# A change to a kernel

A Trainium2 kernel in raw Bass. Each change is traced through the code before it is run; then its result is given, and at the end why.

## The inputs

From the reference program:

~~~python
D_MODEL = 2048
BATCH = 1
SEQ = 256
DEPTH = 1
CTX_LEN = 256
GRID_W = 64
N_DELTA_HEADS = 8
HEAD_DIM = 128
D_DELTA = N_DELTA_HEADS * HEAD_DIM
D_CONV = D_MODEL - D_DELTA
SHORT_CONV_W = 5
CONFORMER_CONV_W = 31
CHUNK = 64
D_FF = -(-(8 * D_MODEL) // (3 * 256)) * 256
EPS = 1e-6
V_END = 3 * D_DELTA
STATE_END = V_END + 4 * N_DELTA_HEADS
Z_END = STATE_END + D_DELTA
D_IN = Z_END + 2 * D_CONV
kernel_name = "hybrid_deltanet_conformer_dit_layer"
_drawn_inputs = setup_inputs
def setup_inputs(seed: int = 0) -> dict:
    key = jax.random.key(seed)
    ks = jax.random.split(key, 24)
    f32 = jnp.float32
    nrm = lambda k, shape, s: jax.random.normal(k, shape, f32) * s
    gain = lambda k, shape: 1.0 + 0.02 * jax.random.normal(k, shape, f32)
    dt = jnp.exp(jax.random.uniform(ks[10], (DEPTH, 2, N_DELTA_HEADS), f32, math.log(1e-3), math.log(1e-1)))
    return {
        "x": nrm(ks[0], (BATCH, SEQ, D_MODEL), 1.0),
        "c": nrm(ks[1], (BATCH, D_MODEL), 1.0),
        "ctx": nrm(ks[2], (BATCH, CTX_LEN, D_MODEL), 1.0),
        "c_ctx": nrm(ks[3], (D_MODEL,), 1.0),
        "w_mod": nrm(ks[4], (DEPTH, D_MODEL, 6 * D_MODEL), 0.5 * D_MODEL ** -0.5),
        "b_mod": nrm(ks[5], (DEPTH, 6 * D_MODEL), 0.02),
        "mix_norm_pre": gain(ks[6], (DEPTH, D_MODEL)),
        "mix_norm_post": gain(ks[7], (DEPTH, D_MODEL)),
        "w_in": nrm(ks[8], (DEPTH, D_MODEL, D_IN), D_MODEL ** -0.5),
        "qkv_conv": nrm(ks[9], (DEPTH, SHORT_CONV_W, 3 * D_DELTA), SHORT_CONV_W ** -0.5),
        "a_log": jnp.log(jax.random.uniform(ks[11], (DEPTH, 2, N_DELTA_HEADS), f32, 1.0, 16.0)),
        "dt_bias": dt + jnp.log(-jnp.expm1(-dt)),
        "delta_out_norm": gain(ks[12], (DEPTH, HEAD_DIM)),
        "conf_dw": nrm(ks[13], (DEPTH, CONFORMER_CONV_W, D_CONV), CONFORMER_CONV_W ** -0.5),
        "conf_ln_w": gain(ks[14], (DEPTH, D_CONV)),
        "conf_ln_b": nrm(ks[15], (DEPTH, D_CONV), 0.02),
        "w_out": nrm(ks[16], (DEPTH, D_MODEL, D_MODEL), D_MODEL ** -0.5),
        "ffn_norm_pre": gain(ks[17], (DEPTH, D_MODEL)),
        "ffn_norm_post": gain(ks[18], (DEPTH, D_MODEL)),
        "w_gate": nrm(ks[19], (DEPTH, D_MODEL, D_FF), D_MODEL ** -0.5),
        "w_up": nrm(ks[20], (DEPTH, D_MODEL, D_FF), D_MODEL ** -0.5),
        "w_down": nrm(ks[21], (DEPTH, D_FF, D_MODEL), D_FF ** -0.5),
    }
def setup_inputs(seed=0):
    import zlib
    import numpy as np
    out = dict(_drawn_inputs(seed))
    spreads = {}
    factors = {'c_ctx': 3.967,
     'mix_norm_pre': 6.905,
     'mix_norm_post': 8.0,
     'delta_out_norm': 22.418,
     'conf_ln_w': 64.0,
     'conf_ln_b': 64.0,
     'ffn_norm_pre': 20.721,
     'ffn_norm_post': 33.372}
    for name, (base, spread) in spreads.items():
        noise = np.random.default_rng([zlib.crc32(name.encode()), seed]).standard_normal(out[name].shape)
        drawn = base * np.exp(spread * noise) if base else spread * noise
        out[name] = jnp.asarray(drawn.astype(out[name].dtype))
    for name, factor in factors.items():
        out[name] = (out[name] * factor).astype(out[name].dtype)
    return out
~~~

## The kernel

This version passes the check below. Parts that the changes do not touch are left out, as marked.

~~~python
from contextlib import ExitStack
import concourse.bass as bass
from concourse import mybir
F32 = mybir.dt.float32
F32R = mybir.dt.float32r
I32 = mybir.dt.int32
ALU = mybir.AluOpType
ACT = mybir.ActivationFunctionType
AX_X = mybir.AxisListType.X
ds = bass.ds
P = 128
D = 2048
KT = D // P
T = 256
NT = T // P
H = 8
NP = H // 2
ROW = 64
W5, W31 = 5, 31
DD = H * P
DC = D - DD
ST_END = 3 * DD + 4 * H
Z_END = ST_END + DD
DFF = 5632
FT = DFF // P
FC = DFF // 512
EPS = 1e-6
RING = 4
AHEAD = 2
UN = 1024
NDW = 15
LEVELS = 7
CTX, LAT, FFN = 0, 1, 2
VC_PRE1, VC_PRE2, VC_POST1, VC_POST2, VC_LNW, VC_LNB, VC_ON = 0, 16, 32, 48, 64, 72, 80
VC_MOD = 128
VC_C5 = 256
VC_C31 = 384
CU_COL = {"q": 0, "k": DD, "v": 2 * DD, "z": ST_END, "a": Z_END, "g": Z_END + DC}
CU_TILE = {"q": 0, "k": 8, "v": 16}
GATE_STEPS = ["bsig", "ny", "nex", "nln", "gg", "pref", "eall", "nbe"]
WINDOWS = [[("k", CTX, 0), ("v", CTX, 0)]] + [
    [("k", CTX, n), ("v", CTX, n), ("a", LAT, n - 1), ("g", LAT, n - 1)] for n in (1, 2, 3)] + [
    [("a", LAT, 3), ("g", LAT, 3), ("k", LAT, 0), ("v", LAT, 0), ("q", LAT, 0), ("z", LAT, 0)]] + [
    [("k", LAT, n), ("v", LAT, n), ("q", LAT, n), ("z", LAT, n)] for n in (1, 2, 3)]
CUS = [cu for w in WINDOWS for cu in w]
PAIRS = [(CTX, p) for p in range(NP)] + [(LAT, p) for p in range(NP)]
WO_FIRST = [(0, kg) for kg in range(4, 8)] + [(1, kg) for kg in range(4, 8)]
WO_REST = [(0, kg) for kg in range(4)] + [(1, kg) for kg in range(4)] + [
    (c, kg) for c in (2, 3) for kg in (4, 5, 6, 7, 0, 1, 2, 3)]
def delta_chunks(s, p):
    lat = s == LAT
    both = range(NT)
    ch = []
    for w in ("k", "q") if lat else ("k",):
        ch.append([("nsq", (s, w, p)), ("nrt", (s, w, p)), ("nrc", (s, w, p)), ("kn", (s, w, p))])
    ch.append([("kT", (s, p)), ("kTc", (s, p))])
    if lat:
        ch.append([("qT", (p, 0)), ("qTc", (p, 0)), ("qdec", (p, 1)), ("qT", (p, 1)), ("qTc", (p, 1)),
                   ("qdec", (p, 2)), ("qT", (p, 2)), ("qTc", (p, 2))])
    sums = [(s, p, t, k) for t in both for k in range(1 + lat)]
    ch[-1].append(("gm", sums[0]))
    for n, key in enumerate(sums):
        ch.append([("dec", key)])
        k = key[:3]
        if key[3] == lat:
            ch[-1].append(("kk", k))
        if n + 1 < len(sums):
            ch[-1].append(("gm", sums[n + 1]))
        if key[3] == lat:
            ch[-1] += [("edec", k), ("gk", k), ("mneg", k), ("mhi", k)]
            ch[-1] += ([("attn", k[1:])] if lat else []) + [("mk", (*k, 0))]
    ch.append([("z", (s, p, t, 0)) for t in both])
    ch.append([x for t in both for x in (("xadd", (s, p, t, 0)), ("yone", (s, p, t)), ("mk", (s, p, t, 1)))])
    for l in range(1, LEVELS):
        ch.append([("z", (s, p, t, l)) for t in both])
        ch.append([(k, (s, p, t, l)) for k in ("zc", "xy") for t in both] + [x for t in both for x in (
            ("xadd", (s, p, t, l)), ("yadd", (s, p, t, l)),
            ("mk", (s, p, t, l + 1)) if l + 1 < LEVELS else ("mlo", (s, p, t)))])
    ch.append([("nr", (s, p, t)) for t in both])
    ch.append([x for t in both for x in (("nrr", (s, p, t)), ("nx", (s, p, t)))])
    ch.append([("xf", (s, p, t)) for t in both])
    for i in range(NT):
        first, last = (not lat and i == 0), (lat and i == 1)
        ch.append([("vb", (s, p, i))] + ([] if last else [("kd", (s, p, i))]) + ([] if first else [("ks", (s, p, i))]))
        ch.append(([] if first else [("r", (s, p, i))]) + [("vn", (s, p, i))])
        ch.append([("vnc", (s, p, i))] + ([] if last else [("st", (s, p, i)), ("stc", (s, p, i))]))
    if lat:
        ch.append([("o", (p,)), ("oc", (p,)), ("osq", (p,)), ("ort", (p,)), ("orc", (p,)), ("on", (p,))])
        ch.append([("oT", (p,)), ("ym", (p,)), ("mix_hi", (p,)), ("mix_lo", (p,))])
    return ch
def norm_chunks():
    ch = [[("lnm", ()), ("cen", ())]]
    ch += [[("csq", (i,)), ("lnv", (i,)), ("lva", (i,))] for i in range(4)]
    ch += [[("lsd", ()), ("lnr", ()), ("lnn", ())]]
    ch += [[("lny", (i,)), ("mix_hi", (NP + i,)), ("mix_lo", (NP + i,))] for i in range(4)]
    return ch
def evacuation(cu):
    what, s, p = cu
    if what in "kvq":
        return [("tap2", cu), ("taps", cu), ("csilu", cu)], [("nat", cu), ("natc", cu)], []
    if what == "z":
        return [("zsilu", cu)], [], []
    if what == "a":
        return [], [], []
    return [("sg", (p,)), ("u", (p,))], [], [[("dw", (p, n))] for n in range(NDW)]
def turn_steps(s):
    return [(k, (s, kp)) for kp in range(8) for k in ("hf", "hhi", "hlo")]
def make_plan():
    plan = [("masks", ()), ("csil", ()), ("c4h", ()), ("c4l", ())]
    mr = [("mr", m, j) for m in range(16) for j in range(8)]
    def unit(u, halves=1, beside=lambda: None):
        plan.extend([("hi", (u,)), ("lo", (u,))])
        for half in range(halves):
            plan.append(("mm", (u, half)))
            beside()
    waiting = [[], 0]
    def place():
        plan.extend(waiting[0][waiting[1]])
        waiting[1] += 1
    def close():
        m = 16 if not mr else mr[0][1]
        if m and ("mcol", (m - 1,)) not in plan:
            plan.extend([("mcol", (m - 1,)), ("mcc", (m - 1,))])
    def gates(n):
        for _ in range(n):
            if mr:
                if mr[0][2] == 0:
                    close()
                key = mr.pop(0)[1:]
                plan.extend([("mtmp", key), ("macp", key)] if on_pool(key[0]) else [("macc", key)])
    turns = [(k, (s, kp)) for s in (CTX, LAT) for kp in range(8) for k in ("xT", "xTc")]
    for half in range(2):
        for j in range(KT):
# ... lines 134 to 146 left out
    assert not turns
    plan.extend([("modcol", ()), ("s1", ())])
    plan.extend(turn_steps(CTX))
    late = []
    for n, window in enumerate(WINDOWS):
        waiting[:] = [delta_chunks(*PAIRS[n - 1]) if n else [], 0]
        soon = []
        slots = len(window) * 8
        done = [0]
        def beside():
            done[0] += 1
            if soon and done[0] >= soon[0][0]:
                plan.extend(soon.pop(0)[1])
            while waiting[1] < len(waiting[0]) * (done[0] - 1) // (slots - 1):
                place()
            if late:
                plan.extend(late.pop(0))
        for k, cu in enumerate(window):
            for g in range(4):
                unit(("win", cu, g), 2, beside)
                gates(1)
                if (n, k) == (0, 0):
                    plan.extend(turn_steps(LAT)[6 * g:6 * g + 6])
            now, then, later = evacuation(cu)
            plan.extend(now)
            if then:
                soon.append((done[0] + 3, then))
            late += later
            if cu == ("g", LAT, 3):
                late += norm_chunks()
            if n == 0:
                unit(("ba", k))
                plan.extend([(x, (k,)) for x in GATE_STEPS])
        for _, steps in soon:
            plan.extend(steps)
        while waiting[1] < len(waiting[0]):
            place()
    assert not late
    waiting[:] = [delta_chunks(LAT, 3), 0]
    done = [0]
    def beside():
        done[0] += 1
        while waiting[1] < len(waiting[0]) * done[0] // (2 * len(WO_FIRST)):
            place()
    for c, kg in WO_FIRST:
        unit(("wo", c, kg), 2, beside)
    gates(len(mr))
    close()
    for q in range(4):
        plan.extend([("gdiag", (0, q)), ("gb", (0, q)), ("gbc", (0, q))])
    plan.append(("s2", ()))
    for c, kg in WO_REST:
# ... lines 199 to 205 left out
    plan.extend([(k, (t, c)) for t in range(NT) for c in range(4) for k in ("pn", "psq")])
    plan.extend([("psm", ()), ("xrt", (FFN,)), ("xrc", (FFN,)), ("xdg", ())])
    plan.extend([(k, (FFN, kp)) for kp in range(8) for k in ("xT", "fm", "fhi", "flo")])
    for q in range(4):
        plan.extend([("gdiag", (1, q)), ("gb", (1, q)), ("gbc", (1, q))])
    plan = splits_ahead(plan)
    ring = [key[0] if kind == "hi" else ("mr", *key) for kind, key in plan if kind in ("hi", "macc", "mtmp")]
    return plan, ring
def on_pool(m):
    return m % 2 == 0
def splits_ahead(plan):
    units = [key[0] for kind, key in plan if kind == "hi"]
    rest = [step for step in plan if step[0] not in ("hi", "lo")]
    moved, n = [], 0
    for kind, key in rest:
        if kind == "mm":
            first = units.index(key[0]) if key[1] == 0 else -1
            while n < len(units) and n <= first + AHEAD:
                moved += [("hi", (units[n],)), ("lo", (units[n],))]
                n += 1
        moved.append((kind, key))
    return moved
def released_by(kind, key):
    if kind == "xy":
        return None
    return {
        "vT": ("vTc", key), "modcol": ("s1", ()), "xT": ("fm" if key and key[0] == FFN else "xTc", key), "pref": ("eall", key), "nat": ("natc", key),
        "kT": ("kTc", key), "qT": ("qTc", key), "dec": ("edec", key[:3]), "kk": ("gk", key),
        "z": ("xadd" if key and key[-1] == 0 else "zc", key), "nr": ("nrr", key), "nx": ("xf", key),
        "ks": ("r", key), "vn": ("vnc", key), "st": ("stc", key), "o": ("oc", key), "oT": ("ym", key),
        "lnm": ("cen", ()), "lnv": ("lva", key), "mcol": ("mcc", key), "gb": ("gbc", key),
    }.get(kind)
def count_steps():
    plan, ring = make_plan()
    count, totals = {}, {}
    for kind, key in plan:
        assert (kind, key) not in count, (kind, key)
        totals[kind] = totals.get(kind, 0) + 1
        count[kind, key] = totals[kind]
    bank, before, reader = {}, {}, {}
    free = [(b, None) for b in range(4, 8)]
    for kind, key in plan:
# ... lines 248 to 256 left out
        if (kind, key) in reader:
# ... lines 258 to 260 left out
def layer(nc, x, cond, ctx, c_ctx, w_mod, b_mod, mix_norm_pre, mix_norm_post, w_in, qkv_conv, a_log, dt_bias,
          delta_out_norm, conf_dw, conf_ln_w, conf_ln_b, w_out, ffn_norm_pre, ffn_norm_post, w_gate, w_up,
          w_down, out):
    PLAN, RINGED, COUNT, TOTALS, BANK, BEFORE = count_steps()
    at_ring = {u: n for n, u in enumerate(RINGED)}
    UNITS = [u for u in RINGED if u[0] != "mr"]
    at_unit = {u: n for n, u in enumerate(UNITS)}
    es = ExitStack()
    with es:
        def alloc(stack):
            return lambda name, shape, dt=F32: stack.enter_context(nc.sbuf_tensor(name, [P, *shape], dt))
# ... lines 272 to 274 left out
        raw = sb("raw", [RING, UN])
# ... lines 276 to 278 left out
        ones = sb("ones", [P])
        vcol = sb("vcol", [632])
# ... lines 281 to 285 left out
        csil = sb("csil", [2, KT])
# ... lines 287 to 290 left out
        with ExitStack() as mixer:
# ... lines 292 to 306 left out
            ex = [mb(f"ex{s}", [3, 2, NT, H]) for s in (CTX, LAT)]
            nega = mb("nega", [16])
            dtb = mb("dtb", [16])
            macc = mb("macc", [512])
            macp = mb("macp", [512])
            with ExitStack() as start:
                st = alloc(start)
                xs = [st("xs_ctx", [NT, D]), st("xs_lat", [NT, D])]
# ... lines 315 to 351 left out
        PS = es.enter_context(nc.psum_tensor("PS", [P, 8, 512], F32))
        def sem(name):
            return es.enter_context(nc.semaphore(name))
        S = {kind: sem(f"s_{kind}") for kind in TOTALS}
        landed = [sem(f"landed{i}") for i in range(RING)]
# ... lines 357 to 360 left out
            sem(f"f_{n}") for n in ("mm", "sg", "an", "tr", "ah", "al", "sq", "yg", "rt", "rc", "out"))
        def need(eng, kind, *key):
            eng.wait_ge(S[kind], COUNT[kind, key])
        def bc(ap, axis, n):
            ap = ap.unsqueeze(axis)
            shape = list(ap.shape)
            shape[axis] = n
            return ap.to_broadcast(shape)
        def aux(eng, kind, key, part=None):
            use = (kind, key) if part is None else (kind, key, part)
            if BEFORE[use]:
                need(eng, BEFORE[use][0], *BEFORE[use][1])
            return BANK[use]
        def first_read(what):
            if what[0] == "ba":
                return [("bsig", what[1:]), ("ny", what[1:])]
            return {"a": [("u", what[2:])], "g": [("sg", what[2:])], "z": [("zsilu", what)]}.get(
                what[0], [("taps", what)])
# ... lines 379 to 388 left out
        def last_mm(u):
            return (u, 1) if u[0] in ("win", "wo") else (u, 0)
        def projection(eng, what):
            need(eng, "mm", *last_unit[what])
            return PS[:, proj_bank[what], :]
        def unit_size(u):
            return KT * 4 * H if u[0] == "ba" else UN
        def wide(u, n):
            return w_hi[:, at_unit[u] % RING, 0:n], w_lo[:, at_unit[u] % RING, 0:n]
# ... lines 398 to 418 left out
        def tile_of(d, i):
            return i if d == 0 else 1 - i
        R0, B0 = len(RINGED), TOTALS["hi"]
        NG = FC * 16
        ND = 4 * (FT // 2)
# ... lines 424 to 426 left out
        def _(sp):
            sp.dma_start(csil[:, CTX, :], c_ctx.rearrange("(p j) -> p j", j=KT)).then_inc(small_in["c"], 16)
            sp.dma_start(csil[:, LAT, :], cond[0].rearrange("(p j) -> p j", j=KT)).then_inc(small_in["c"], 16)
            for n, u in enumerate(RINGED):
                if n >= RING:
                    old = RINGED[n - RING]
                    if old[0] == "mr":
                        need(sp, "macp" if on_pool(old[1]) else "macc", *old[1:])
                    else:
                        need(sp, "hi", old)
                        need(sp, "lo", old)
                src = unit_source(u)
                dst = raw[:, n % RING, 0:unit_size(u)]
                if len(src.shape) == 3:
                    dst = dst.rearrange("p (a b) -> p a b", a=src.shape[1])
                sp.dma_start(dst, src).then_inc(landed[n % RING], 16)
                if n == 8:
                    for s, a in ((0, ctx), (1, x)):
                        sp.dma_start(xs[s][:, :, :], a[0].rearrange("(t p) n -> p t n", p=P)).then_inc(
                            small_in[f"x{s}"], 16)
            def gate_up(c, c16):
                for i in range(16):
                    sp.wait_ge(S["hi"], B0 - RING + 1 + i + c16)
                    sp.wait_ge(S["lo"], B0 - RING + 1 + i + c16)
                    src = w_gate_v if i < 8 else w_up_v
                    k = 2 * (i % 8)
                    cols = slice(c * 512, (c + 1) * 512) if isinstance(c, int) else ds(c * 512, 512)
                    sp.dma_start(raw[:, (R0 + i) % RING, :].rearrange("p (a b) -> p a b", a=2),
                                 src[:, k:k + 2, cols]).then_inc(landed[(R0 + i) % RING], 16)
# ... lines 456 to 458 left out
            for v in range(ND):
                U = NG + v
# ... lines 461 to 473 left out
        def _(pool):
            n_chain = [0]
            def link(ins):
                n_chain[0] += 1
                ins.then_inc(ch_pool, 1)
                pool.wait_ge(ch_pool, n_chain[0])
# ... lines 480 to 516 left out
            for kind, key in PLAN:
# ... lines 518 to 601 left out
                        ins = pool.tensor_tensor(kd[:, 2 * d:2 * d + 2, :], kvq["k"][:, par, tile_of(d, i), :, :],
                                                 bc(ex[s][:, 1, d, tile_of(d, i), 2 * p:2 * p + 2], 2, P), ALU.mult)
                    ins.then_inc(S[kind], 1)
                elif kind == "macp":
                    m, j = key
                    need(pool, "mtmp", *key)
                    a, b = (raw[:, at_ring["mr", m, j] % RING, 512 * k:512 * (k + 1)] for k in range(2))
                    if j == 0:
                        if m >= 2:
                            need(pool, "mcol", m - 2)
                        pool.tensor_tensor(macp[:, :], a, b, ALU.add).then_inc(S[kind], 1)
                    else:
                        need(pool, "macp", m, j - 1)
                        link(pool.tensor_tensor(macp[:, :], a, macp[:, :], ALU.add))
                        pool.tensor_tensor(macp[:, :], b, macp[:, :], ALU.add).then_inc(S[kind], 1)
                elif kind == "s2":
                    need(pool, "mix_lo", NP - 1)
                    pool.dma_start(x1[:, :, :], x_v).then_inc(x_again, 16)
        @block.scalar
        def _(act):
            def copy(out_ap, in_ap, kind):
                act.activation(out_ap, in_ap, ACT.Copy).then_inc(S[kind], 1)
            def gate_spread(w, q):
                need(act, "gb", w, q)
                if (w, q) == (1, 0):
                    need(act, "pn", 1, 3)
                copy(gw_all[:, 512 * q:512 * (q + 1)], PS[:, BANK["gb", (w, q)], :], "gbc")
            for kind, key in PLAN:
# ... lines 630 to 648 left out
                elif kind == "hi":
                    u, = key
                    n = at_ring[u]
                    act.wait_ge(landed[n % RING], 16 * (n // RING + 1))
                    if split_before[u]:
                        need(act, "mm", *last_mm(split_before[u]))
                    sz = unit_size(u)
                    copy(wide(u, sz)[0], raw[:, n % RING, 0:sz], kind)
                elif kind == "mtmp":
                    m, j = key
                    n = at_ring["mr", m, j]
                    act.wait_ge(landed[n % RING], 16 * (n // RING + 1))
                    need(act, "csil")
                    for k in range(2):
                        r = raw[:, n % RING, 512 * k:512 * (k + 1)]
                        ins = act.activation(r, r, ACT.Copy, scale=csil[:, LAT, 2 * j + k:2 * j + k + 1])
                    ins.then_inc(S[kind], 1)
                elif kind == "xsq":
                    s, t = key
                    act.wait_ge(small_in[f"x{s}"], 16)
# ... lines 669 to 731 left out
                    ins.then_inc(S[kind], 1)
                elif kind == "csilu":
                    n = conv_cus.index(key)
                    need(act, "taps", *key)
                    act.activation(sil[:, n % 2, :, :], sil[:, n % 2, :, :], ACT.Silu).then_inc(S[kind], 1)
                elif kind == "natc":
                    what, s, p = key
# ... lines 739 to 885 left out
            def split(n, land, mm_done):
                act.wait_ge(landed[(R0 + n) % RING], land)
                act.wait_ge(f_mm, mm_done)
                copy(w_hi[:, (B0 + n) % RING, :], raw[:, (R0 + n) % RING, :], "hi")
            def turned_hi(cs, c1):
                act.wait_ge(f_tr, c1)
                for t in range(NT):
                    act.activation(act_hi[:, cs, P * t:P * (t + 1)],
                                   PS[:, 4 + t, :].rearrange("p (a b) -> p a b", a=4), ACT.Copy).then_inc(f_ah, 1)
# ... lines 895 to 935 left out
        def _(dve):
            n_chain = [0]
            def step(ins, lag=0):
                n_chain[0] += 1
                ins.then_inc(ch_dve, 1)
                if n_chain[0] > lag:
                    dve.wait_ge(ch_dve, n_chain[0] - lag)
            def four(ap):
                return ap.rearrange("p (a b) -> p a b", a=4)
            def gate_diagonal(w, q):
                need(dve, "mcc", 15)
                need(dve, "mix_lo", NP - 1)
                if (w, q) != (0, 0):
                    need(dve, "gb", *((w, q - 1) if q else (0, 3)))
                for i in range(4):
                    g = (0, 3 * KT)[w] + 4 * q + i
                    v = (VC_POST1, VC_POST2)[w] + 4 * q + i
                    ins = dve.tensor_scalar(sgf[:, 0, P * i:P * (i + 1)], ident[:, :], modc[:, g:g + 1],
                                            vcol[:, v:v + 1], ALU.mult, ALU.mult)
                ins.then_inc(S["gdiag"], 1)
            for kind, key in PLAN:
# ... lines 957 to 1065 left out
                    step(dve.tensor_scalar(g["nbeta"][:, :, :, :], g["beta"][:, :, :, :], -1.0, None, ALU.mult))
                    dve.tensor_tensor(g["y0"][:, :, :, :], g["nbeta"][:, :, :, :], ex[s][:, 0, :, :, :],
                                      ALU.mult).then_inc(done, 1)
                elif kind == "taps":
                    n = conv_cus.index(key)
                    what, s, p = key
                    need(dve, "tap2", *key)
                    pr = projection(dve, key)
                    for tap in (0, 1, 3, 4):
                        off = tap - W5 // 2
                        a, b = max(0, -off), T - max(0, off)
                        for h in range(2):
                            col = VC_C5 + tap * 24 + CU_TILE[what] + 2 * p + h
                            o = sil[:, n % 2, h, a:b]
                            ins = dve.scalar_tensor_tensor(out=o, in0=pr[:, T * h + a + off:T * h + b + off],
                                                           scalar=vcol[:, col:col + 1], in1=o, op0=ALU.mult,
                                                           op1=ALU.add)
                            if (tap, h) != (4, 1):
                                step(ins, 1)
                    ins.then_inc(done, 1)
                elif kind == "nsq":
                    s, what, p = key
# ... lines 1088 to 1257 left out
                    dve.scalar_tensor_tensor(out=cacc[:, :, :], in0=bc(PS[:, BANK["lnm", ()], 0:T], 1, 8),
                                             scalar=-1.0 / DC, in1=cacc[:, :, :], op0=ALU.mult,
                                             op1=ALU.add).then_inc(done, 1)
# ... lines 1261 to 1275 left out
                elif kind == "macc":
                    m, j = key
                    n = at_ring["mr", m, j]
                    dve.wait_ge(landed[n % RING], 16 * (n // RING + 1))
                    if j == 0:
                        need(dve, "csil")
                        if m >= 2:
                            need(dve, "mcol", m - 2)
                        step(dve.tensor_scalar(macc[:, :], raw[:, n % RING, 0:512], csil[:, LAT, 0:1], None, ALU.mult))
                    else:
                        need(dve, "macc", m, j - 1)
                        step(dve.scalar_tensor_tensor(out=macc[:, :], in0=raw[:, n % RING, 0:512],
                                                      scalar=csil[:, LAT, 2 * j:2 * j + 1], in1=macc[:, :],
                                                      op0=ALU.mult, op1=ALU.add))
                    dve.scalar_tensor_tensor(out=macc[:, :], in0=raw[:, n % RING, 512:1024],
                                             scalar=csil[:, LAT, 2 * j + 1:2 * j + 2], in1=macc[:, :],
                                             op0=ALU.mult, op1=ALU.add).then_inc(done, 1)
                elif kind == "mcc":
                    m, = key
                    need(dve, "mcol", m)
                    dve.tensor_tensor(modc[:, 4 * m:4 * m + 4], PS[:, BANK["mcol", key], 0:4],
                                      vcol[:, VC_MOD + 4 * m:VC_MOD + 4 * m + 4], ALU.add).then_inc(done, 1)
                elif kind == "gdiag" and key[0] == 0:
                    gate_diagonal(*key)
# ... lines 1300 to 1321 left out
            def split(n, count):
                dve.wait_ge(S["hi"], count)
                slot = (B0 + n) % RING
                dve.tensor_tensor(w_lo[:, slot, :], raw[:, (R0 + n) % RING, :], w_hi[:, slot, :].bitcast(F32),
                                  ALU.subtract).then_inc(S["lo"], 1)
            def product(c, static):
                dve.wait_ge(f_mm, c * 16)
                dve.wait_ge(f_sg, c)
                if not (static and c < 2):
                    dve.wait_ge(f_tr, c - 1)
                dve.tensor_tensor(anf[:, :, :], PS[:, 2:4, :], sgf[:, :, :], ALU.mult).then_inc(f_an, 1)
            def turned_lo(cs, c1, ah):
                dve.wait_ge(f_ah, ah)
                for t in range(NT):
                    dve.tensor_tensor(act_lo[:, cs, P * t:P * (t + 1)], four(PS[:, 4 + t, :]),
                                      act_hi[:, cs, P * t:P * (t + 1)].bitcast(F32), ALU.subtract).then_inc(f_al, 1)
            def gate_up(c, static):
                for i in range(16):
                    split(i, c * 16 + (B0 + i + 1))
                    if static and c == 0:
                        if 2 <= i < 6:
                            gate_diagonal(1, i - 2)
                        continue
                    if i == 3:
                        product(c, static)
                    if i == 9:
                        turned_lo(slice(4 * (c - 1), 4 * c) if static else ds(c * 4 - 4, 4), c, c * 2)
# ... lines 1349 to 1379 left out
        def _(pe):
            def product(out_ap, a, b, cols, start, stop, grouped=False):
                for n, (i, j) in enumerate(((0, 0), (0, 1), (1, 0))):
                    ins = pe.matmul(out_ap, a[i], b[j], start=start and n == 0, stop=stop and n == 2,
                                    skip_group_check=grouped)
                return ins
            def turn4(bank_, srcs):
                for n, src in enumerate(srcs):
                    ins = pe.transpose(PS[:, bank_, P * n:P * (n + 1)], src, ident[:, :])
                return ins
            def gate_sum(w, q):
                need(pe, "gdiag", w, q)
                b = aux(pe, "gb", (w, q))
                pe.matmul(PS[:, b, :], ones[:, :], sgf[:, 0, :], start=True, stop=True).then_inc(S["gb"], 1)
            for kind, key in PLAN:
# ... lines 1395 to 1552 left out
                elif kind == "xy":
# ... lines 1554 to 1556 left out
                    bx, by = aux(pe, kind, key, "x"), aux(pe, kind, key, "y")
                    for n in range(4):
                        pe.matmul(PS[:, bx, P * n:P * (n + 1)], yi[:, t, n, :], zi[:, t, n, :], start=True, stop=True)
                    for n in range(4):
                        pe.matmul(PS[:, by, P * n:P * (n + 1)], zi[:, t, n, :], yi[:, t, n, :], start=True, stop=False)
                        ins = pe.matmul(PS[:, by, P * n:P * (n + 1)], id_r[:, :], yi[:, t, n, :], start=False,
                                        stop=True)
                    ins.then_inc(done, 1)
                elif kind == "nr":
                    s, p, t = key
                    need(pe, "mlo", *key)
                    need(pe, "xadd", s, p, t, LEVELS - 1)
                    b = aux(pe, kind, key)
                    for n in range(4):
                        for k, w in enumerate((mhi[:, t, n, :], mkl[:, t, n, :], nid_r[:, :])):
                            ins = pe.matmul(PS[:, b, P * n:P * (n + 1)], w, xi[:, t, n, :], start=k == 0, stop=k == 2)
                    ins.then_inc(done, 1)
                elif kind == "nx":
                    s, p, t = key
# ... lines 1576 to 1639 left out
                    ins.then_inc(done, 1)
                elif kind == "mcol":
                    m, = key
                    need(pe, "macp" if on_pool(m) else "macc", m, 7)
                    sums_m = macp if on_pool(m) else macc
                    b = aux(pe, kind, key)
                    for n in range(4):
                        ins = pe.matmul(PS[:, b, n:n + 1], sums_m[:, P * n:P * (n + 1)], ones[:, 0:1],
                                        start=True, stop=True)
                    ins.then_inc(done, 1)
                elif kind == "gb" and key[0] == 0:
                    gate_sum(*key)
            def unit(slot, ready, k0, left, banks, first, last):
                pe.wait_ge(S["hi"], ready)
                pe.wait_ge(S["lo"], ready)
                for k in range(2):
                    col = slice(512 * k, 512 * (k + 1))
                    for t in range(NT):
                        tok = slice(P * t, P * (t + 1))
                        ins = product(PS[:, banks + t, :], (left[0][:, k0 + k, tok], left[1][:, k0 + k, tok]),
                                      (w_hi[:, slot, col], w_lo[:, slot, col]), 512, first and k == 0, last and k == 1)
                ins.then_inc(f_mm, 1)
            def turn(c, static):
                pe.wait_ge(f_an, c)
                if static and c == 1:
                    need(pe, "gbc", 1, 3)
                else:
                    pe.wait_ge(f_al, c * 2 - 2)
                for t in range(NT):
                    ins = turn4(4 + t, [anf[:, t, P * f:P * (f + 1)] for f in range(4)])
                ins.then_inc(f_tr, 1)
# ... lines 1671 to 1700 left out
_INS = ["x", "c", "ctx", "c_ctx", "w_mod", "b_mod", "mix_norm_pre", "mix_norm_post", "w_in", "qkv_conv", "a_log",
        "dt_bias", "delta_out_norm", "conf_dw", "conf_ln_w", "conf_ln_b", "w_out", "ffn_norm_pre", "ffn_norm_post",
        "w_gate", "w_up", "w_down"]
def kernel(**inputs):
# ... lines 1705 to 1709 left out
    for name in _INS:
        a = np.ascontiguousarray(inputs[name])
        arrays[f"in_{name}_dram"] = a
        args.append(nc.dram_tensor(f"in_{name}_dram", a.shape, mybir.dt.from_np(a.dtype), kind="ExternalInput").ap())
    args.append(nc.dram_tensor("out_dram", (1, T, D), F32, kind="ExternalOutput").ap())
# ... lines 1715 to 1717 left out
~~~

## The check

Each version is built for the chip and then run in the instruction-level simulator with its race detector on. The run must end, and the outputs must be finite and agree with the reference within bounds. A version can fail by a data race, a semaphore race, a deadlock, NaN or inf, wrong values, a read of memory that it has not written, or a refusal by the build. The simulator fills memory that was never written with NaN and refuses most reads of bytes that still belong to an earlier tile. The race detector takes semaphore waits and drains, with what follows from them, as order. Queue order serves between TensorE's matmuls and transposes, except in the row-tile case below; on another engine it does not order a compute instruction's write after an earlier compute instruction's read, whatever the distance. It also counts as data races, when nothing orders them, two engines on one PSUM bank and 32-partition quadrant, reads included; two matmuls from different row tiles of one tiling mode into one bank and quadrant; and two Pool instructions in which different Q7 cores both read or both write the same 16 partitions, the cores being counted from each operand's start partition. A wait on an engine's compute instruction covers its earlier compute instructions. Most reads of SBUF or PSUM bytes last written under another tensor's name are refused, padding included.

## Change 1, to the kernel above

~~~diff
--- before.py
+++ after.py
@@ -28,6 +28,8 @@
 RING = 4
 AHEAD = 2
 UN = 1024
+SLACK = 0
+PAR = 1
 NDW = 15
 LEVELS = 7
 CTX, LAT, FFN = 0, 1, 2
@@ -44,15 +46,19 @@
     [("k", LAT, n), ("v", LAT, n), ("q", LAT, n), ("z", LAT, n)] for n in (1, 2, 3)]
 CUS = [cu for w in WINDOWS for cu in w]
 PAIRS = [(CTX, p) for p in range(NP)] + [(LAT, p) for p in range(NP)]
-WO_FIRST = [(0, kg) for kg in range(4, 8)] + [(1, kg) for kg in range(4, 8)]
-WO_REST = [(0, kg) for kg in range(4)] + [(1, kg) for kg in range(4)] + [
-    (c, kg) for c in (2, 3) for kg in (4, 5, 6, 7, 0, 1, 2, 3)]
+WO_FIRST = [(c, kg) for c in (0, 1) for kg in (4, 5, 6, 7, 0, 1, 2)]
+WO_REST = [(0, 3), (1, 3)] + [(c, kg) for c in (2, 3) for kg in (4, 5, 6, 7, 0, 1, 2, 3)]
 def delta_chunks(s, p):
     lat = s == LAT
     both = range(NT)
     ch = []
     for w in ("k", "q") if lat else ("k",):
-        ch.append([("nsq", (s, w, p)), ("nrt", (s, w, p)), ("nrc", (s, w, p)), ("kn", (s, w, p))])
+        start = [("nsq", (s, w, p)), ("nrt", (s, w, p))]
+        if ch:
+            ch[-1] += start
+        else:
+            ch.append(start)
+        ch.append([("nrc", (s, w, p)), ("kn", (s, w, p))])
     ch.append([("kT", (s, p)), ("kTc", (s, p))])
     if lat:
         ch.append([("qT", (p, 0)), ("qTc", (p, 0)), ("qdec", (p, 1)), ("qT", (p, 1)), ("qTc", (p, 1)),
@@ -69,8 +75,8 @@
         if key[3] == lat:
             ch[-1] += [("edec", k), ("gk", k), ("mneg", k), ("mhi", k)]
             ch[-1] += ([("attn", k[1:])] if lat else []) + [("mk", (*k, 0))]
-    ch.append([("z", (s, p, t, 0)) for t in both])
-    ch.append([x for t in both for x in (("xadd", (s, p, t, 0)), ("yone", (s, p, t)), ("mk", (s, p, t, 1)))])
+    ch.append([("z", (s, p, t, 0)) for t in both] + [("yone", (s, p, t)) for t in both])
+    ch.append([x for t in both for x in (("xadd", (s, p, t, 0)), ("mk", (s, p, t, 1)))])
     for l in range(1, LEVELS):
         ch.append([("z", (s, p, t, l)) for t in both])
         ch.append([(k, (s, p, t, l)) for k in ("zc", "xy") for t in both] + [x for t in both for x in (
@@ -85,19 +91,20 @@
         ch.append(([] if first else [("r", (s, p, i))]) + [("vn", (s, p, i))])
         ch.append([("vnc", (s, p, i))] + ([] if last else [("st", (s, p, i)), ("stc", (s, p, i))]))
     if lat:
-        ch.append([("o", (p,)), ("oc", (p,)), ("osq", (p,)), ("ort", (p,)), ("orc", (p,)), ("on", (p,))])
+        ch.append([("o", (p,)), ("oc", (p,)), ("osq", (p,)), ("ort", (p,))])
+        ch.append([("orc", (p,)), ("on", (p,))])
         ch.append([("oT", (p,)), ("ym", (p,)), ("mix_hi", (p,)), ("mix_lo", (p,))])
     return ch
 def norm_chunks():
-    ch = [[("lnm", ()), ("cen", ())]]
-    ch += [[("csq", (i,)), ("lnv", (i,)), ("lva", (i,))] for i in range(4)]
+    ch = [[("lnm", ())], [("cen", ())], [("csq", (0,))]]
+    ch += [[("lnv", (i,)), ("lva", (i,))] + ([("csq", (i + 1,))] if i < 3 else []) for i in range(4)]
     ch += [[("lsd", ()), ("lnr", ()), ("lnn", ())]]
     ch += [[("lny", (i,)), ("mix_hi", (NP + i,)), ("mix_lo", (NP + i,))] for i in range(4)]
     return ch
 def evacuation(cu):
     what, s, p = cu
     if what in "kvq":
-        return [("tap2", cu), ("taps", cu), ("csilu", cu)], [("nat", cu), ("natc", cu)], []
+        return [("tap2", cu), ("tapa", cu)], [(1, [("taps", cu)]), (2, [("csilu", cu)]), (4, [("nat", cu), ("natc", cu)])], []
     if what == "z":
         return [("zsilu", cu)], [], []
     if what == "a":
@@ -113,10 +120,24 @@
         for half in range(halves):
             plan.append(("mm", (u, half)))
             beside()
-    waiting = [[], 0]
-    def place():
-        plan.extend(waiting[0][waiting[1]])
-        waiting[1] += 1
+    pieces = []
+    soon = []
+    late = []
+    slot = [0, 0, 0]
+    def beside():
+        slot[0] += 1
+        if soon and slot[0] >= soon[0][0]:
+            plan.extend(soon.pop(0)[1])
+        for n in range(2):
+            level = pieces and pieces[0][0][0] in ("z", "zc")
+            if pieces and (n == 0 or (len(pieces) > slot[1] - slot[0] + SLACK and not level)):
+                if n == 0 and level and (pieces[0][0][0] == "z") == (slot[0] % 2 == 0):
+                    break
+                plan.extend(pieces.pop(0))
+                if level:
+                    break
+        if late and (slot[0] % 2 == PAR or 2 * len(late) > slot[2] - slot[0]):
+            plan.extend(late.pop(0))
     def close():
         m = 16 if not mr else mr[0][1]
         if m and ("mcol", (m - 1,)) not in plan:
@@ -124,10 +145,9 @@
     def gates(n):
         for _ in range(n):
             if mr:
-                if mr[0][2] == 0:
+                if mr[0][2] == 3:
                     close()
-                key = mr.pop(0)[1:]
-                plan.extend([("mtmp", key), ("macp", key)] if on_pool(key[0]) else [("macc", key)])
+                plan.append(("macc", mr.pop(0)[1:]))
     turns = [(k, (s, kp)) for s in (CTX, LAT) for kp in range(8) for k in ("xT", "xTc")]
     for half in range(2):
         for j in range(KT):
@@ -147,21 +167,13 @@
     assert not turns
     plan.extend([("modcol", ()), ("s1", ())])
     plan.extend(turn_steps(CTX))
-    late = []
     for n, window in enumerate(WINDOWS):
-        waiting[:] = [delta_chunks(*PAIRS[n - 1]) if n else [], 0]
-        soon = []
-        slots = len(window) * 8
-        done = [0]
-        def beside():
-            done[0] += 1
-            if soon and done[0] >= soon[0][0]:
-                plan.extend(soon.pop(0)[1])
-            while waiting[1] < len(waiting[0]) * (done[0] - 1) // (slots - 1):
-                place()
-            if late:
-                plan.extend(late.pop(0))
+        if n:
+            pieces += delta_chunks(*PAIRS[n - 1])
+        slot[1] = slot[0] + 8 * len(window)
         for k, cu in enumerate(window):
+            rest = [c[0] for c in window[k:]]
+            slot[2] = slot[0] + 8 * (rest.index("g") + 1 if "g" in rest else len(rest))
             for g in range(4):
                 unit(("win", cu, g), 2, beside)
                 gates(1)
@@ -169,8 +181,7 @@
                     plan.extend(turn_steps(LAT)[6 * g:6 * g + 6])
             now, then, later = evacuation(cu)
             plan.extend(now)
-            if then:
-                soon.append((done[0] + 3, then))
+            soon += [(slot[0] + wait, steps) for wait, steps in then]
             late += later
             if cu == ("g", LAT, 3):
                 late += norm_chunks()
@@ -179,17 +190,14 @@
                 plan.extend([(x, (k,)) for x in GATE_STEPS])
         for _, steps in soon:
             plan.extend(steps)
-        while waiting[1] < len(waiting[0]):
-            place()
+        soon.clear()
     assert not late
-    waiting[:] = [delta_chunks(LAT, 3), 0]
-    done = [0]
-    def beside():
-        done[0] += 1
-        while waiting[1] < len(waiting[0]) * done[0] // (2 * len(WO_FIRST)):
-            place()
+    pieces += delta_chunks(LAT, 3)
+    slot[1] = slot[0] + 2 * len(WO_FIRST)
     for c, kg in WO_FIRST:
         unit(("wo", c, kg), 2, beside)
+    for piece in pieces:
+        plan.extend(piece)
     gates(len(mr))
     close()
     for q in range(4):
@@ -209,21 +217,30 @@
     for q in range(4):
         plan.extend([("gdiag", (1, q)), ("gb", (1, q)), ("gbc", (1, q))])
     plan = splits_ahead(plan)
-    ring = [key[0] if kind == "hi" else ("mr", *key) for kind, key in plan if kind in ("hi", "macc", "mtmp")]
+    ring = [key[0] if kind == "hi" else ("mr", *key) for kind, key in plan if kind in ("hi", "macc")]
     return plan, ring
-def on_pool(m):
-    return m % 2 == 0
 def splits_ahead(plan):
     units = [key[0] for kind, key in plan if kind == "hi"]
     rest = [step for step in plan if step[0] not in ("hi", "lo")]
-    moved, n = [], 0
-    for kind, key in rest:
-        if kind == "mm":
-            first = units.index(key[0]) if key[1] == 0 else -1
-            while n < len(units) and n <= first + AHEAD:
-                moved += [("hi", (units[n],)), ("lo", (units[n],))]
-                n += 1
+    firsts = [n for n, (kind, key) in enumerate(rest) if kind == "mm" and key[1] == 0]
+    after = dict(zip(firsts, firsts[1:] + [len(rest)]))
+    moved, placed, current = [], {"hi": 0, "lo": 0}, -1
+    def split(kind, last):
+        while placed[kind] < len(units) and placed[kind] <= last:
+            moved.append((kind, (units[placed[kind]],)))
+            placed[kind] += 1
+    for n, (kind, key) in enumerate(rest):
+        if n in after:
+            current += 1
+            levels = any(step[0] in ("zc", "yadd") for step in rest[n:after[n]])
+            ahead = AHEAD - 1 if levels else AHEAD
+            split("hi", current + ahead)
+            split("lo", current + ahead)
         moved.append((kind, key))
+        if kind == "yadd" and key[2] == NT - 1:
+            split("hi", min(placed["hi"], current + AHEAD + 1))
+        if kind == "zc" and key[2] == NT - 1:
+            split("lo", min(placed["lo"], placed["hi"] - 1))
     return moved
 def released_by(kind, key):
     if kind == "xy":
@@ -307,8 +324,7 @@
             ex = [mb(f"ex{s}", [3, 2, NT, H]) for s in (CTX, LAT)]
             nega = mb("nega", [16])
             dtb = mb("dtb", [16])
-            macc = mb("macc", [512])
-            macp = mb("macp", [512])
+            macc = mb("macc", [2, 512])
             with ExitStack() as start:
                 st = alloc(start)
                 xs = [st("xs_ctx", [NT, D]), st("xs_lat", [NT, D])]
@@ -431,7 +447,7 @@
                 if n >= RING:
                     old = RINGED[n - RING]
                     if old[0] == "mr":
-                        need(sp, "macp" if on_pool(old[1]) else "macc", *old[1:])
+                        need(sp, "macc", *old[1:])
                     else:
                         need(sp, "hi", old)
                         need(sp, "lo", old)
@@ -602,18 +618,6 @@
                         ins = pool.tensor_tensor(kd[:, 2 * d:2 * d + 2, :], kvq["k"][:, par, tile_of(d, i), :, :],
                                                  bc(ex[s][:, 1, d, tile_of(d, i), 2 * p:2 * p + 2], 2, P), ALU.mult)
                     ins.then_inc(S[kind], 1)
-                elif kind == "macp":
-                    m, j = key
-                    need(pool, "mtmp", *key)
-                    a, b = (raw[:, at_ring["mr", m, j] % RING, 512 * k:512 * (k + 1)] for k in range(2))
-                    if j == 0:
-                        if m >= 2:
-                            need(pool, "mcol", m - 2)
-                        pool.tensor_tensor(macp[:, :], a, b, ALU.add).then_inc(S[kind], 1)
-                    else:
-                        need(pool, "macp", m, j - 1)
-                        link(pool.tensor_tensor(macp[:, :], a, macp[:, :], ALU.add))
-                        pool.tensor_tensor(macp[:, :], b, macp[:, :], ALU.add).then_inc(S[kind], 1)
                 elif kind == "s2":
                     need(pool, "mix_lo", NP - 1)
                     pool.dma_start(x1[:, :, :], x_v).then_inc(x_again, 16)
@@ -654,15 +658,6 @@
                         need(act, "mm", *last_mm(split_before[u]))
                     sz = unit_size(u)
                     copy(wide(u, sz)[0], raw[:, n % RING, 0:sz], kind)
-                elif kind == "mtmp":
-                    m, j = key
-                    n = at_ring["mr", m, j]
-                    act.wait_ge(landed[n % RING], 16 * (n // RING + 1))
-                    need(act, "csil")
-                    for k in range(2):
-                        r = raw[:, n % RING, 512 * k:512 * (k + 1)]
-                        ins = act.activation(r, r, ACT.Copy, scale=csil[:, LAT, 2 * j + k:2 * j + k + 1])
-                    ins.then_inc(S[kind], 1)
                 elif kind == "xsq":
                     s, t = key
                     act.wait_ge(small_in[f"x{s}"], 16)
@@ -732,6 +727,7 @@
                     ins.then_inc(S[kind], 1)
                 elif kind == "csilu":
                     n = conv_cus.index(key)
+                    need(act, "tapa", *key)
                     need(act, "taps", *key)
                     act.activation(sil[:, n % 2, :, :], sil[:, n % 2, :, :], ACT.Silu).then_inc(S[kind], 1)
                 elif kind == "natc":
@@ -1066,22 +1062,21 @@
                     step(dve.tensor_scalar(g["nbeta"][:, :, :, :], g["beta"][:, :, :, :], -1.0, None, ALU.mult))
                     dve.tensor_tensor(g["y0"][:, :, :, :], g["nbeta"][:, :, :, :], ex[s][:, 0, :, :, :],
                                       ALU.mult).then_inc(done, 1)
-                elif kind == "taps":
+                elif kind in ("tapa", "taps"):
                     n = conv_cus.index(key)
                     what, s, p = key
+                    h = 0 if kind == "tapa" else 1
                     need(dve, "tap2", *key)
                     pr = projection(dve, key)
                     for tap in (0, 1, 3, 4):
                         off = tap - W5 // 2
                         a, b = max(0, -off), T - max(0, off)
-                        for h in range(2):
-                            col = VC_C5 + tap * 24 + CU_TILE[what] + 2 * p + h
-                            o = sil[:, n % 2, h, a:b]
-                            ins = dve.scalar_tensor_tensor(out=o, in0=pr[:, T * h + a + off:T * h + b + off],
-                                                           scalar=vcol[:, col:col + 1], in1=o, op0=ALU.mult,
-                                                           op1=ALU.add)
-                            if (tap, h) != (4, 1):
-                                step(ins, 1)
+                        col = VC_C5 + tap * 24 + CU_TILE[what] + 2 * p + h
+                        o = sil[:, n % 2, h, a:b]
+                        ins = dve.scalar_tensor_tensor(out=o, in0=pr[:, T * h + a + off:T * h + b + off],
+                                                       scalar=vcol[:, col:col + 1], in1=o, op0=ALU.mult, op1=ALU.add)
+                        if tap != 4:
+                            step(ins)
                     ins.then_inc(done, 1)
                 elif kind == "nsq":
                     s, what, p = key
@@ -1281,14 +1276,14 @@
                         need(dve, "csil")
                         if m >= 2:
                             need(dve, "mcol", m - 2)
-                        step(dve.tensor_scalar(macc[:, :], raw[:, n % RING, 0:512], csil[:, LAT, 0:1], None, ALU.mult))
+                        step(dve.tensor_scalar(macc[:, m % 2, :], raw[:, n % RING, 0:512], csil[:, LAT, 0:1], None, ALU.mult))
                     else:
                         need(dve, "macc", m, j - 1)
-                        step(dve.scalar_tensor_tensor(out=macc[:, :], in0=raw[:, n % RING, 0:512],
-                                                      scalar=csil[:, LAT, 2 * j:2 * j + 1], in1=macc[:, :],
+                        step(dve.scalar_tensor_tensor(out=macc[:, m % 2, :], in0=raw[:, n % RING, 0:512],
+                                                      scalar=csil[:, LAT, 2 * j:2 * j + 1], in1=macc[:, m % 2, :],
                                                       op0=ALU.mult, op1=ALU.add))
-                    dve.scalar_tensor_tensor(out=macc[:, :], in0=raw[:, n % RING, 512:1024],
-                                             scalar=csil[:, LAT, 2 * j + 1:2 * j + 2], in1=macc[:, :],
+                    dve.scalar_tensor_tensor(out=macc[:, m % 2, :], in0=raw[:, n % RING, 512:1024],
+                                             scalar=csil[:, LAT, 2 * j + 1:2 * j + 2], in1=macc[:, m % 2, :],
                                              op0=ALU.mult, op1=ALU.add).then_inc(done, 1)
                 elif kind == "mcc":
                     m, = key
@@ -1557,19 +1552,23 @@
                     bx, by = aux(pe, kind, key, "x"), aux(pe, kind, key, "y")
                     for n in range(4):
                         pe.matmul(PS[:, bx, P * n:P * (n + 1)], yi[:, t, n, :], zi[:, t, n, :], start=True, stop=True)
+                    pe.matmul(PS[:, by, :], id_r[:, :], yi[:, t, :, :].rearrange("p a b -> p (a b)"), start=True,
+                              stop=False, skip_group_check=True)
                     for n in range(4):
-                        pe.matmul(PS[:, by, P * n:P * (n + 1)], zi[:, t, n, :], yi[:, t, n, :], start=True, stop=False)
-                        ins = pe.matmul(PS[:, by, P * n:P * (n + 1)], id_r[:, :], yi[:, t, n, :], start=False,
-                                        stop=True)
+                        ins = pe.matmul(PS[:, by, P * n:P * (n + 1)], zi[:, t, n, :], yi[:, t, n, :], start=False,
+                                        stop=n == 3, skip_group_check=True)
                     ins.then_inc(done, 1)
                 elif kind == "nr":
                     s, p, t = key
                     need(pe, "mlo", *key)
                     need(pe, "xadd", s, p, t, LEVELS - 1)
                     b = aux(pe, kind, key)
+                    pe.matmul(PS[:, b, :], nid_r[:, :], xi[:, t, :, :].rearrange("p a b -> p (a b)"), start=True,
+                              stop=False, skip_group_check=True)
                     for n in range(4):
-                        for k, w in enumerate((mhi[:, t, n, :], mkl[:, t, n, :], nid_r[:, :])):
-                            ins = pe.matmul(PS[:, b, P * n:P * (n + 1)], w, xi[:, t, n, :], start=k == 0, stop=k == 2)
+                        for k, w in enumerate((mhi[:, t, n, :], mkl[:, t, n, :])):
+                            ins = pe.matmul(PS[:, b, P * n:P * (n + 1)], w, xi[:, t, n, :], start=False,
+                                            stop=(n, k) == (3, 1), skip_group_check=True)
                     ins.then_inc(done, 1)
                 elif kind == "nx":
                     s, p, t = key
@@ -1640,11 +1639,10 @@
                     ins.then_inc(done, 1)
                 elif kind == "mcol":
                     m, = key
-                    need(pe, "macp" if on_pool(m) else "macc", m, 7)
-                    sums_m = macp if on_pool(m) else macc
+                    need(pe, "macc", m, 7)
                     b = aux(pe, kind, key)
                     for n in range(4):
-                        ins = pe.matmul(PS[:, b, n:n + 1], sums_m[:, P * n:P * (n + 1)], ones[:, 0:1],
+                        ins = pe.matmul(PS[:, b, n:n + 1], macc[:, m % 2, P * n:P * (n + 1)], ones[:, 0:1],
                                         start=True, stop=True)
                     ins.then_inc(done, 1)
                 elif kind == "gb" and key[0] == 0:
~~~

### Trace

1. Hunks in order.
 - Constants: `SLACK`, `PAR` added. `WO_FIRST` grows from 8 to 14 units; `WO_REST` starts at `(0, 3), (1, 3)`.
 - `delta_chunks`: `nrt`/`nrc` and `ort`/`orc` are cut apart; `yone` moves beside `z` level 0.
 - `norm_chunks`: `lnm`, `cen`, `csq` get separate chunks.
 - `evacuation`: `tapa` now, `taps` +1, `csilu` +2, `nat` +4 slots.
 - `beside`: parity placement of pieces and late steps.
 - `gates`: only `macc`, with `close()` at j == 3.
 - `splits_ahead`: separate `hi` and `lo` positions.
 - `macc` becomes `[2, 512]`; `macp`, `mtmp` and their waits go.
 - DVE: taps split by h. PE: `xy` and `nr` take one 512-column identity matmul first.

2. Space and semaphores. `macc` and `macp` held 512+512 fp32; `[2, 512]` is the same 4096 bytes. Kinds lose `mtmp` and `macp` and gain `tapa`, so S has one semaphore fewer.

3. Do the double-buffered sums race? There are 32 cus × 4 units = 128 `gates(1)` calls in the windows for 128 `mr` keys. At m=0, j=3, `close()` sees m=0 and adds nothing. At m=1, j=3 it adds `mcol 0`, before `macc (2,0)`, which waits `need(dve, "mcol", m - 2)`. At m=15, j=3 comes `mcol 14`; the final `close()` adds 15. `mcol` waits `need(pe, "macc", m, 7)`. Within a row, `need(dve, "macc", m, j - 1)` orders the accumulation and `step` orders its two halves. The raw slot is released by `need(sp, "macc", *old[1:])`. All removed waits belonged to removed operations.

4. Do the tap halves race? `tapa` updates `sil[..., 0, ...]` and `taps` updates h=1; their writes are disjoint. Each tap but the last is followed by `step(ins)`, now with lag 0, so the next same-h update waits. Both wait for `tap2`. `csilu` waits for both. The projection bank's next writer goes by `first_read`, which names `taps`; that is the later DVE instruction and covers `tapa`.

5. Can the later `taps` make a deadlock? `taps` lands after half 0 of the next win unit. Between `tapa` and it DVE has window 0's gate steps, which need the `ba` matmul, and splits for units ahead. If `ba` shared k's bank, that would be a cycle; `proj_bank` is left out, so no such sharing is shown. With alternating banks, v's matmul may wait on k's `taps`, but `taps` waits on nothing of v. Each cu has 8 slots, so +1, +2 and +4 all precede the next evacuation, and a window's end flushes `soon`.

6. Are four auxiliary banks enough? `z` holds two between chunks; in the `zc` chunk both are released before two `xy` steps take four. Therefore any bank held across an even slot by something else could exhaust the pool. `lnm` now holds its bank until `cen` in a later chunk. Window 4 covers slots 113..160. Late starts with 15 `dw`, slot[2]=128: 2·15 > 15, so one per slot, empty at 127. After `("g", LAT, 3)` late is 15+12=27 with slot[2]=160. Slot s holds 156−s entries, placed every slot while s < 152. `lnm` is placed at 144, `cen` at 145.

7. Which pieces run there? CTX has 28 chunks. Chunks 1 to 5 take 113..117; `z` 0 is refused at even 118 and placed at 119, `xadd` at 120, then six z/zc pairs at 121..132. The remaining nine take 133..141. No piece lies in 144 or 145, so `lnm` never meets an `xy`. Late then runs 152: four left, placed at 153, 155, 157, 159, and `assert not late` holds.

8. LAT windows: 35 chunks, 32 slots. Slot 161 places two (34 > 31), 162 two, 163 two, 164..166 one each; `z` 0 falls on odd 167, `xadd` on 168, levels on 169..180 and twelve last chunks on 181..192. Nothing remains. `nat` and `mcol` need one bank, taken and released in adjacent steps, beside at most two held between chunks.

9. The output phase: slots 257..284. `z` 0 waits for 263, levels run 265..276, and the twelve remaining chunks fit by doubling up, ending at 284. Units kg 0..2 use token products of pairs 0..2, whose `mix_lo` steps were planned in windows 5 to 7; only kg 3 needs pair 3. The PE wait for a `wo` unit is left out. A wait per kg is satisfied; a wait naming pair 3 for every kg below 4 would deadlock, but no printed line says so. Per c the order remains 4,5,6,7,0,1,2,3, so first and last units of an accumulation stay.

10. Can `hi` run too far ahead? In a level unit c, after `yadd` of t=1, `hi` of c+3 is placed. It writes slot (c+3)%4, that of c−1, whose matmuls precede in the plan; `need(act, "mm", *last_mm(split_before[u]))` is the guard. Its `lo` comes at the next unit's `zc`, with last = placed hi − 1, and waits for `hi`. The next `hi`, c+4, follows it. With `macc` between, ring item n−4 for `hi` c+4 is c+2, already split; without `macc` it is c. No cycle arises. The last four ring entries are still units, so the FFN formula `B0 - RING + 1 + i` holds.

11. `yone` before `xadd`: does it need `xadd`, or rely on it for write-after-read on `yi`? Its body is left out. At level 1 the transpose side can be formed from the level-0 mask alone, and the previous pair's chain has `xf` after its PE reads; no printed line contradicts this. It remains an unseen risk.

12. New matmuls. `xy`: the identity product starts the bank over 512 fp32 columns, exactly 2 KiB. This sets all bits; the following `start=False` products add. By the Trainium skill's PSUM page, a matmul without first_mm accumulates where bits are set. Their quarters are disjoint, and the bx bank is separate. `nr` repeats the pattern: −xi first, then mhi and mkl products. The sums equal the old ones up to rounding. Both wait through `aux` before the first write, and the final instruction carries the increment. The `yi` and `xi` views are contiguous [P, 512].

13. `norm_chunks` and normalisation orders: `csq(i+1)` still follows `lva(i)`, and `nrc` still follows `nrt` within one pair, so shared scratch sees the same sequence. `dw` is emptied before each next `u`: in window 2, fifteen odd slots among 32 suffice.

14. Weighing: no printed line gives a certain fault. The riskiest access is the early `hi` into slot (c−1)%4, closed by the `last_mm(split_before[u])` wait; the bank pool is closed by the count in steps 6 and 7. Residual risk lies in unseen `yone` and `wo` waits. The forecast is that the version passes.

Verdict before the run: it passes the check (chance of passing: 77 in 100).

### Result

The version passed the check.

## Why change 1 passed

A near version deadlocked:

~~~text
DeadlockException: Deadlock detected!
simulate(): machine quiescent with 9 timeline(s) still parked — deadlock:
  Core 0: DVE waits for an instruction of its own.
  The program has branches, so an instruction said to be still to come may never run.
  Core 0: DVE is stuck at I-6266 (EventSemaphore, just before kernel.py:1225): s_dw (Sem176) is 38 and must be >= 45. DVE I-6277 (TensorScalarPtr, kernel.py:1244) would add 1, but comes 6 instructions after this wait, on the same engine; 21 more instructions would add to it.
[cut]
~~~

From that version to this one:

~~~diff
--- before.py
+++ after.py
@@ -124,5 +124,5 @@
     soon = []
     late = []
-    slot = [0, 0]
+    slot = [0, 0, 0]
     def beside():
         slot[0] += 1
@@ -137,5 +137,5 @@
                 if level:
                     break
-        if late and (slot[0] % 2 == PAR or 2 * len(late) > slot[1] - slot[0]):
+        if late and (slot[0] % 2 == PAR or 2 * len(late) > slot[2] - slot[0]):
             plan.extend(late.pop(0))
     def close():
@@ -173,4 +173,6 @@
         slot[1] = slot[0] + 8 * len(window)
         for k, cu in enumerate(window):
+            rest = [c[0] for c in window[k:]]
+            slot[2] = slot[0] + 8 * (rest.index("g") + 1 if "g" in rest else len(rest))
             for g in range(4):
                 unit(("win", cu, g), 2, beside)
~~~

The fragile place is the convolution backlog. `evacuation` of each "g" puts 15 `dw` steps in `late`, and the next `u` must not be planned before they are out. Window 4 is the exception: `("g", LAT, 3)` is its second CU, so it ends at slot 128 while the window ends at 160.

The near version measured urgency against `slot[1]`, 160. At slot 113 the test `2 * len(late) > slot[1] - slot[0]` is 30 > 47, false, and it stays false on the even slots up to 128. Only the 8 odd slots 113..127 took a step. That gives 30 + 8 = 38 `dw` steps planned, exactly the message's value against the 45 needed. The missing 7 came later on DVE itself, so it waited for its own instruction. The 22 increments still to come are 7 plus the 15 of the last pair. The waiting step is likely `u` of pair 3; its body is left out.

Here `slot[2] = slot[0] + 8 * (rest.index("g") + 1 if "g" in rest else len(rest))` is 128 for both of the first CUs. The test is then 30 > 15, one step leaves per slot, and `late` is empty at 127. The deciding rule comes from code and message: an in-order queue cannot pass a wait that only its own later instructions satisfy.

On a chip. No chip run of this version is shown, and a pass in the simulator leaves that open.

The trace in hindsight. The forecast was right. Steps 6 and 13 decided it: "one per slot, empty at 127" and "`dw` is emptied before each next `u`". Step 14 ranked the early `hi` above this deadline. Step 10 is false: "`hi` of c+3 is placed". At the first level unit 0..c+1 are placed, so `min(placed["hi"], current + AHEAD + 1)` gives c+2, and each later level unit again c+2. Also false there: "Its `lo` comes at the next unit's `zc`"; `split("lo", current + ahead)` places it at that unit's head. Step 14 repeats the wrong slot, "(c−1)%4"; it is (c+2)%4. Steps 5, 9 and 11 rested on left-out lines (`proj_bank`, the `wo` wait, `yone`); the pass settles them for the simulator.

To carry over. When in-order steps are spread over later slots, count the backlog at the next step that waits for all of them, especially in the irregular window where that step comes well before the window ends.
